# A change to a kernel

A Trainium2 kernel in Tile. Each change is traced through the code before it is run; then its result is given, and at the end why.

## The inputs

From the reference program:

~~~python
D_MODEL = 2048
BATCH = 1
SEQ = 256
DEPTH = 1
GRID_W = 64
MEM_LEN = 256
ATT_HEAD_DIM = 128
ATT_WIDTH = D_MODEL // 2
ATT_HEADS = ATT_WIDTH // ATT_HEAD_DIM
ATT_KV_HEADS = 2
Q_BLOCK = 128
ROPE_THETA = 10000.0
ML_WIDTH = D_MODEL - ATT_WIDTH
ML_HEADS = 4
ML_V_DIM = ML_WIDTH // ML_HEADS
ML_QK_DIM = ML_V_DIM // 2
ML_CHUNK = 64
MIX_WIDTH = ATT_WIDTH + ML_WIDTH
IN_SPLITS = (ATT_WIDTH, ATT_KV_HEADS * ATT_HEAD_DIM, ATT_KV_HEADS * ATT_HEAD_DIM,
             ML_HEADS * ML_QK_DIM, ML_HEADS * ML_QK_DIM, ML_WIDTH, ML_WIDTH,
             2 * ML_HEADS, 2 * ML_HEADS)
IN_TOTAL = sum(IN_SPLITS)
XA_HEADS = 4
XA_HEAD_DIM = D_MODEL // XA_HEADS
PEER_HEADS = 8
PEER_NKEYS = 128
PEER_EXPERTS = PEER_NKEYS * PEER_NKEYS
PEER_TOPK = 16
PEER_QDIM = 256
PEER_BLOCK = 128
ALPHA = (2.0 * DEPTH) ** 0.25
BETA = (8.0 * DEPTH) ** -0.25
LN_EPS = 1e-5
RMS_EPS = 1e-6
kernel_name = "hybrid_attn_mlstm_peer_encoder"
_first_inputs = setup_inputs
~~~

The reference program's inputs, by name, type and shape:

~~~text
x: float32 [1, 256, 2048]
mem: float32 [1, 256, 2048]
w_in: float32 [1, 2048, 4624]
b_igate: float32 [1, 2, 4]
b_fgate: float32 [1, 2, 4]
att_q_norm: float32 [1, 128]
att_k_norm: float32 [1, 128]
ml_norm: float32 [1, 1024]
w_out: float32 [1, 2048, 2048]
ln1_g: float32 [1, 2048]
ln1_b: float32 [1, 2048]
xa_wq: float32 [1, 2048, 2048]
xa_wk: float32 [1, 2048, 2048]
xa_wv: float32 [1, 2048, 2048]
xa_wo: float32 [1, 2048, 2048]
ln2_g: float32 [1, 2048]
ln2_b: float32 [1, 2048]
peer_wq: float32 [1, 2048, 2048]
peer_subkeys: float32 [1, 8, 2, 128, 128]
peer_u: float32 [1, 16384, 2048]
peer_v: float32 [1, 16384, 2048]
ln3_g: float32 [1, 2048]
ln3_b: float32 [1, 2048]
~~~

## The kernel

This version passes the check below. Parts that the changes do not touch are left out, as marked.

~~~python
import math
from collections import deque
from contextlib import ExitStack
import concourse.bass as bass
import concourse.tile as tile
from concourse import mybir
from concourse.masks import make_identity
# ... lines 8 to 13 stand in the diff
P = 128
T = 256
NT = 2
D = 2048
KT = D // P
ALPHA = 2.0 ** 0.25
LN_EPS = 1e-5
RMS_EPS = 1e-6
NEG = -1.0e30
# ... lines 23 to 28 stand in the diff
         dbg=None, nq=NQ):
    nc = tc.nc
    V, S, G, PE = nc.vector, nc.scalar, nc.gpsimd, nc.tensor
    dbg = dbg or {}
    def dump(name, ap):
        if name in dbg:
            nc.sync.dma_start(dbg[name], ap)
    ctx = ExitStack()
    def pool(name, bufs=1, space=None, stack=ctx):
        kw = {"space": space} if space is not None else {}
        return stack.enter_context(tc.tile_pool(name=name, bufs=bufs, **kw))
    PS = bass.MemoryType.PSUM
    cp = pool("const")
# ... lines 42 to 44 left out
    hi_p = pool("hi", 3)
    lo_p = pool("lo", 3)
    ps_tp = pool("ps_tp", 2, PS)
    ps_ms = pool("ps_ms", 2, PS)
    ps_pj = pool("ps_pj", 4, PS)
    dram = pool("dram", 1, bass.MemoryType.DRAM)
    def tp_tile(name):
        return ps_tp.tile([P, 512], F32, name=name, tag="tp")
    def ms_tile(name):
        return ps_ms.tile([P, 512], F32, name=name, tag="ms")
    def pj_tile(name):
        return ps_pj.tile([P, 512], F32, name=name, tag="pj")
    def raw_tile(name):
        return raw_p.tile([P, 2048], F32, name=name, tag="raw")
    S.preload_act_table_set("natural_log_exp_and_others")
    ident = cp.tile([P, P], F32, name="ident")
    make_identity(nc, ident)
    iota = cp.tile([P, P], F32, name="iota")
    G.iota(iota, [[1, P]], channel_multiplier=0, allow_small_or_imprecise_dtypes=True)
    eps_c = cp.tile([P, 2], F32, name="eps_c")
    G.memset(eps_c[:, 0:1], RMS_EPS)
    G.memset(eps_c[:, 1:2], LN_EPS)
    def copy_on(eng, dst, src):
        if eng == 0:
            S.copy(dst, src)
        else:
            V.tensor_copy(dst, src)
    def split(hi, lo, src):
        S.copy(hi, src)
        V.tensor_tensor(lo, src, hi.bitcast(F32), ALU.subtract)
    def rsqrt(dst, src, scale, eps_ap, tmp_pool, n, nm):
        v = tmp_pool.tile([P, n], F32, name=f"rsv_{nm}", tag=f"rsv{n}")
        t = tmp_pool.tile([P, n], F32, name=f"rst_{nm}", tag=f"rst{n}")
        V.tensor_scalar(v, src, scale, eps_ap, ALU.mult, ALU.add)
        S.activation(t, v, AF.Ln)
        S.activation(dst, t, AF.Exp, scale=-0.5)
        V.tensor_tensor(t, dst, dst, ALU.mult)
        V.tensor_tensor(t, t, v, ALU.mult)
        V.tensor_scalar(t, t, -0.5, 1.5, ALU.mult, ALU.add)
        V.tensor_tensor(dst, dst, t, ALU.mult)
    def new_op(p, nm):
        return (p.tile([P, KT, T], F32R, name=nm + "_h", tag="oph"),
                p.tile([P, KT, T], F32R, name=nm + "_l", tag="opl"))
    def op_chunk(op, src, kg, nm, parts=1):
        xs = raw_tile(f"{nm}s{kg}")[:, :1024].rearrange("p (k t) -> p k t", k=4)
        n = 4 // parts
        for i in range(parts):
            k = slice(i * n, i * n + n)
            nc.sync.dma_start(xs[:, k, :], src[kg][:, k, :])
            ko = slice(kg * 4 + i * n, kg * 4 + i * n + n)
            split(op[0][:, ko, :], op[1][:, ko, :], xs[:, k, :])
    def proj_gen(op, w, width, nm, consumer, ps_tile=None, before=None):
        ps = [(ps_tile or pj_tile)(f"{nm}_ps{t}") for t in range(NT)]
        for kg in range(4):
            if before is not None:
                before(kg)
            raw = raw_tile(f"{nm}_r{kg}").rearrange("p (k c) -> p k c", k=4)[:, :, :width]
            if before is not None and kg == 0:
                for k2 in range(4):
                    nc.scalar.dma_start(raw[:, k2, :], w[kg][:, k2, :])
            else:
                nc.sync.dma_start(raw, w[kg])
            for k2 in range(2):
                hi = hi_p.tile([P, 1024], F32R, name=f"{nm}_h{kg}{k2}", tag="hi")
                lo = lo_p.tile([P, 1024], F32R, name=f"{nm}_l{kg}{k2}", tag="lo")
                hv = hi.rearrange("p (k c) -> p k c", k=2)[:, :, :width]
                lv = lo.rearrange("p (k c) -> p k c", k=2)[:, :, :width]
                if before is not None and kg == 0:
                    for kk in range(2):
                        split(hv[:, kk, :], lv[:, kk, :], raw[:, 2 * k2 + kk, :])
                else:
                    split(hv, lv, raw[:, 2 * k2:2 * k2 + 2, :])
                for kk in range(2):
                    k = kg * 4 + k2 * 2 + kk
                    st, sp = k == 0, k == KT - 1
                    for t in range(NT):
                        s = slice(t * P, (t + 1) * P)
                        PE.matmul(ps[t][:, :width], op[0][:, k, s], hv[:, kk, :], start=st, stop=False)
                        PE.matmul(ps[t][:, :width], op[1][:, k, s], hv[:, kk, :], start=False, stop=False)
                    for t in range(NT):
                        s = slice(t * P, (t + 1) * P)
                        PE.matmul(ps[t][:, :width], op[0][:, k, s], lv[:, kk, :], start=False, stop=sp)
            if kg == 3:
                late.append(lambda: consumer(ps))
            yield
    late = deque()
    side = deque()
    def flush():
        while late:
            late.popleft()()
    def step(n, q=side, fl=True):
        if fl:
            flush()
        while n > 0 and q:
            if next(q[0], "end") == "end":
# ... lines 140 to 142 left out
    def proj(*a, n=0, **k):
        g = proj_gen(*a, **k)
        for i, _ in enumerate(g):
            step(n, fl=i < 3)
    def proj_pair(a, b, lead):
        ga, gb = proj_gen(*a), proj_gen(*b)
        for g, n in ((ga, lead), (gb, lead), (ga, 4 - lead), (gb, 4 - lead)):
            for _ in range(n):
                next(g)
                flush()
# ... lines 153 to 163 left out
    hA = acc_p.tile([P, NT, D], F32, name="hA", tag="acc")
# ... lines 165 to 169 left out
    G.memset(mva[:, :, :, 256:257], 1.0)
    def to_hA(c0):
        def f(ps):
            for t in range(NT):
                copy_on(t, hA[:, t, c0:c0 + 512], ps[t])
        return f
    def softmax_rows(sp, p, nblk, scale, nm):
        mx = ap2x.tile([P, nblk], F32, name=f"mx{nm}", tag=f"mx{nblk}")
        ls = ap2x.tile([P, nblk], F32, name=f"ls{nm}", tag=f"ls{nblk}")
        V.tensor_reduce(mx, sp, AX.X, ALU.max)
        V.tensor_scalar(mx, mx, -scale, None, ALU.mult)
        for j in range(nblk):
            S.activation(p[:, j, :], sp[:, j, :], AF.Exp, bias=mx[:, j:j + 1], scale=scale,
                         accum_out=ls[:, j:j + 1])
        V.reciprocal(ls, ls)
        for j in range(nblk):
            V.tensor_scalar(p[:, j, :], p[:, j, :], ls[:, j:j + 1], None, ALU.mult)
    ap2x = ap2
    def rope(parts, heads, nm):
        nh_ = len(heads)
        ss = ap_.tile([P, NT, nh_], F32, name=f"ss{nm}")
        for tt in range(NT):
            for i, h in enumerate(heads):
                scr = ap2.tile([P, 256], F32, name=f"sq{nm}{tt}{h}", tag="sq")
                S.activation(scr[:, :P], hA[:, tt, h * P:(h + 1) * P], AF.Square,
                             accum_out=ss[:, tt, i:i + 1])
            yield
        rs = ap_.tile([P, NT, nh_], F32, name=f"rs{nm}")
        rsqrt(rs.rearrange("p a b -> p (a b)"), ss.rearrange("p a b -> p (a b)"),
              1.0 / P, eps_c[:, 0:1], ap_, NT * nh_, nm)
        for tt in range(NT):
            i0 = 0
            for h0, nh, w_ in parts:
                qv = hA[:, tt, h0 * P:(h0 + nh) * P].rearrange("p (h f) -> p h f", h=nh)
                V.tensor_tensor(qv, qv, rs[:, tt, i0:i0 + nh].unsqueeze(2).to_broadcast([P, nh, P]), ALU.mult)
# ... lines 205 to 209 left out
                for g_ in range(2):
                    for hf in range(2):
                        G.tensor_tensor(t6[:, :, g_, hf, :], q6[:, :, g_, 1 - hf, :],
                                        s6[:, g_, hf, :].unsqueeze(1).to_broadcast([P, nh, 32]), ALU.mult)
                V.tensor_tensor(t1, qv, tabc[:, w_, tt].unsqueeze(1).to_broadcast([P, nh, P]), ALU.mult)
                V.tensor_tensor(qv, t1, t2, ALU.add)
                i0 += nh
                yield
    kT = ap_.tile([P, 2, T], F32, name="kT")
    def gqa(hps):
        def heads_T(dst, h0, nm):
            tp = tp_tile(nm)
# ... lines 222 to 230 left out
        for hp in hps:
# ... lines 232 to 236 left out
            for tt in range(NT):
                sp = ms_tile(f"gsp{hp}{tt}")
# ... lines 239 to 261 left out
    def mgates():
# ... lines 263 to 266 left out
        rows = raw_tile("gate_rows")
        li, lf, b = (rows[:4, i * 512:(i + 1) * 512].rearrange("p (a b) -> p a b", a=2) for i in range(3))
        zz = rows[:4, 1536:1536 + T]
        for dst, c0 in ((li, 0), (lf, 8)):
# ... lines 271 to 305 left out
        G.affine_select(msk[:, 0, :], msk[:, 0, :], pattern=[[1, P]], compare_op=ALU.is_ge, fill=NEG,
                        base=0, channel_multiplier=-1)
        G.affine_select(msk[:, 1, :], msk[:, 1, :], pattern=[[-1, P]], compare_op=ALU.is_ge, fill=NEG,
                        base=0, channel_multiplier=1)
# ... lines 310 to 313 left out
    def mlstm(h):
# ... lines 315 to 322 left out
        for st in range(2):
# ... lines 324 to 329 left out
        for d in range(2):
            bc = tp_tile(f"mbc{h}{d}")
            PE.matmul(bc[:, :T], sel[:, h, :], nM[:, d, :], start=True, stop=True)
            dd = ap2.tile([P, 3, P], F32, name=f"mD{h}{d}", tag="mD")
# ... lines 334 to 364 left out
    def mlstm_out():
        hm, mss = ml["hm"], ml["mss"]
        rs = ap_.tile([P, NT, 4], F32, name="mrs")
# ... lines 368 to 374 left out
        for kp in range(4):
# ... lines 376 to 380 left out
            sl = slice(8 + kp * 2, 10 + kp * 2)
# ... lines 382 to 385 left out
        S.activation(tmp, tmp, AF.Exp, scale=-1.0)
        S.activation(tmp, tmp, AF.Ln, bias=1.0)
# ... lines 388 to 400 left out
    def c_g(ps):
        for t in range(NT):
            V.tensor_copy(gt[:, t, :], ps[t][:, 248:264])
        side.append(mgates())
        for t in range(NT):
            sig(t, slice(776, 1024), ps[t][:, 0:248])
    def c_mo(c0, w):
        def f(ps):
            for t in range(NT):
                sig(t, slice(c0, c0 + w), ps[t][:, :w])
        return f
    def small_loads():
        nc.scalar.dma_start(mlrow[:, :1024], ml_norm.to_broadcast([P, 1024]))
        nc.scalar.dma_start(lnc, lncol)
        csr = raw_tile("csr")
# ... lines 416 to 419 left out
        nc.scalar.dma_start(grow[:, 0, :], att_q_norm.to_broadcast([P, P]))
        nc.scalar.dma_start(grow[:, 1, :], att_k_norm.to_broadcast([P, P]))
        nc.scalar.dma_start(bgate[:, 0:8], b_igate.rearrange("o a b -> o (a b)").to_broadcast([P, 8]))
        nc.scalar.dma_start(bgate[:, 8:16], b_fgate.rearrange("o a b -> o (a b)").to_broadcast([P, 8]))
        for w_ in range(2):
            V.tensor_tensor(tabc[:, w_], cs[:, 0], grow[:, w_].unsqueeze(1).to_broadcast([P, NT, P]), ALU.mult)
            for hf in range(2):
                dst = tabs[:, w_].rearrange("p n (g h f) -> p n g h f", g=2, h=2)
                sn = cs[:, 1].rearrange("p n (g h f) -> p n g h f", g=2, h=2)
                gr = grow[:, w_].rearrange("p (g h f) -> p g h f", g=2, h=2)
                for n in range(NT):
                    V.tensor_tensor(dst[:, n, :, hf, :], sn[:, n, :, hf, :], gr[:, :, 1 - hf, :], ALU.mult)
# ... lines 432 to 438 left out
    late.append(lambda: side.extend([rope(((8, 2, 1), (0, 4, 0)), (8, 9, 0, 1, 2, 3), "a"), gqa((0, 1))]))
    proj(xop, w_inA[1], 512, "p1", to_hA(512), n=3)
    late.append(lambda: side.extend([rope(((4, 4, 0),), (4, 5, 6, 7), "b"), gqa((2, 3))]))
# ... lines 442 to 444 left out
    late.append(lambda: side.extend([mlstm(0), mlstm(1)]))
    proj(xop, w_inA[6], 512, "p6", c_mv(2), n=4)
    late.append(lambda: side.extend([mlstm(2), mlstm(3)]))
# ... lines 448 to 458 left out
    res = acc_p.tile([P, NT, D], F32, name="res1", tag="acc")
    for tt in range(NT):
        nc.sync.dma_start(res[:, tt, :], x[0, tt * P:(tt + 1) * P, :])
    def add_res(bn, blk):
        def f(ps):
            c = slice(blk * 512, (blk + 1) * 512)
            for t in range(NT):
                V.scalar_tensor_tensor(res[:, t, c], res[:, t, c], ALPHA, ps[t], ALU.mult, ALU.add)
                V.bn_stats(bn[:, t, blk, :], res[:, t, c])
        return f
    def ln_stats(bn, nm, pl):
        mv = pl.tile([P, NT, 2], F32, name=f"mv{nm}", tag="lnmv")
        rs = pl.tile([P, NT], F32, name=f"lrs{nm}", tag="lnrs")
        nb = pl.tile([P, NT], F32, name=f"lnb{nm}", tag="lnnb")
        for t in range(NT):
            V.bn_aggr(mv[:, t, :], bn[:, t])
        rsqrt(rs, mv[:, :, 1], 1.0, eps_c[:, 1:2], pl, NT, f"ln{nm}")
        V.scalar_tensor_tensor(nb, mv[:, :, 0], -1.0, rs, ALU.mult, ALU.mult)
        return rs, nb, mv
    def ln_to_op(op, bn, li_, nm, pl, pl2):
        rs, nb, mv = ln_stats(bn, nm, pl)
        for blk in range(4):
            c = slice(blk * 512, (blk + 1) * 512)
            S.activation(res[:, 0, c], res[:, 0, c], AF.Identity, bias=nb[:, 0:1], scale=rs[:, 0:1])
            V.tensor_scalar(res[:, 1, c], res[:, 1, c], rs[:, 1:2], nb[:, 1:2], ALU.mult, ALU.add)
            for kp in range(2):
                tp = tp_tile(f"{nm}tp{blk}{kp}")
                tm = pl2.tile([P, 2, T], F32, name=f"{nm}tm{blk}{kp}", tag="lntm")
                k0 = blk * 4 + kp * 2
                for j in range(2):
                    for tt in range(NT):
                        PE.transpose(tp[:, j * T + tt * P:j * T + (tt + 1) * P],
                                     res[:, tt, (k0 + j) * P:(k0 + j + 1) * P], ident)
                for j in range(2):
                    V.tensor_scalar(tm[:, j, :], tp[:, j * T:(j + 1) * T],
                                    lnc[:, 2 * li_, k0 + j:k0 + j + 1], lnc[:, 2 * li_ + 1, k0 + j:k0 + j + 1],
                                    ALU.mult, ALU.add)
                hv, lv = op[0][:, k0:k0 + 2, :], op[1][:, k0:k0 + 2, :]
                S.copy(hv, tm)
                V.tensor_tensor(lv, tm, hv.bitcast(F32), ALU.subtract)
    def ln_res(g_row, b_row, nm):
        gr = raw_tile(f"{nm}g")
        br = raw_tile(f"{nm}b")
        nc.sync.dma_start(gr, g_row.to_broadcast([P, D]))
        nc.sync.dma_start(br, b_row.to_broadcast([P, D]))
        for t in range(NT):
            G.tensor_tensor(res[:, t, :], res[:, t, :], gr, ALU.mult)
            G.tensor_tensor(res[:, t, :], res[:, t, :], br, ALU.add)
# ... lines 507 to 511 left out
    flush()
# ... lines 513 to 518 left out
    cv = cr_.tile([P, NT, D], F32, name="cv")
    def block_T(dst, ps, nm):
        kb = cr2.tile([P, NT, 512], F32, name=f"kb{nm}", tag="kb")
        for t in range(NT):
            copy_on(t, kb[:, t, :], ps[t])
        for kp in range(2):
            tp = tp_tile(f"{nm}btp{kp}")
            for j in range(2):
                for tt in range(NT):
                    PE.transpose(tp[:, j * T + tt * P:j * T + (tt + 1) * P],
# ... lines 529 to 540 left out
    flush()
    ln_res(ln1_g, ln1_b, "l1r")
    oop = new_op(opA_p, "oT")
    def cross_head(h):
        def f(ps):
            qT = cr2.tile([P, 4, T], F32, name=f"cqT{h}", tag="cqT")
            block_T(qT, ps, f"q{h}")
            sp = ms_tile(f"csp{h}")
            for tt in range(NT):
                for k in range(4):
                    PE.matmul(sp[:, tt * T:(tt + 1) * T], qT[:, k, tt * P:(tt + 1) * P], ckT[:, h * 4 + k, :],
                              start=k == 0, stop=k == 3)
            p = cr2.tile([P, 2, T], F32, name=f"cp{h}", tag="cp")
            softmax_rows(sp.rearrange("p (a b) -> p a b", a=2), p, 2, 512 ** -0.5, f"c{h}")
            tp = tp_tile(f"cpt{h}")
            for sc in range(2):
                for tt in range(NT):
                    PE.transpose(tp[:, sc * T + tt * P:sc * T + (tt + 1) * P],
                                 p[:, tt, sc * P:(sc + 1) * P], ident)
            pT = cr2.tile([P, 2, T], F32, name=f"cpT{h}", tag="cpT")
            S.copy(pT.rearrange("p a b -> p (a b)"), tp)
            for kp in range(2):
                o = ms_tile(f"co{h}{kp}")
                for j in range(2):
                    c0 = h * 512 + (kp * 2 + j) * P
                    for sc in range(2):
                        PE.matmul(o[:, j * T:(j + 1) * T], cv[:, sc, c0:c0 + P], pT[:, sc, :],
                                  start=sc == 0, stop=sc == 1)
                sl = slice(h * 4 + kp * 2, h * 4 + kp * 2 + 2)
                split(oop[0][:, sl, :], oop[1][:, sl, :], o.rearrange("p (a b) -> p a b", a=2))
# ... lines 571 to 573 left out
    flush()
# ... lines 575 to 577 left out
    proj(*wx[2])
    proj(*wx[3])
    flush()
    x2op = new_op(opB_p, "x2T")
    ln_to_op(x2op, bn2, 1, "l2", cr_, cr2)
    dump("x2_h", x2op[0].bitcast(F32))
    dump("x2_l", x2op[1].bitcast(F32))
    st2.close()
    st1.close()
    stU = ExitStack()
    ghp = pool("gh", min(LEAD, nq), None, stU)
    sm_ = pool("small", 1, None, stU)
    gd = dram.tile([P, 16, P, 16], F32, name="gate_dram")
# ... lines 591 to 597 stand in the diff
    slT = ta.tile([P, 3, T], F32, name="slT")
    tvs = [ta.tile([P, 16, 16], F32, name=f"tv{t}") for t in range(NT)]
    tis = [ta.tile([P, 16, 16], U32, name=f"ti{t}") for t in range(NT)]
    def top16(vals, idx, src, scratch):
        V.max(vals[:, 0:8], src)
        V.max_index(idx[:, 0:8], vals[:, 0:8], src)
        V.match_replace(scratch, vals[:, 0:8], src, -3.0e38)
        V.max(vals[:, 8:16], scratch)
        V.max_index(idx[:, 8:16], vals[:, 8:16], scratch)
    def topk1(blk, tt, sS):
        for j in range(4):
            scr = ta2.tile([P, P], F32, name=f"scr{blk}{tt}{j}", tag="scr")
            top16(tvs[tt][:, blk * 4 + j, :], tis[tt][:, blk * 4 + j, :], sS[:, j, :], scr)
            if j % 2:
                yield
    def c_pq(blk):
        def f(ps):
            qbT = raw_tile(f"pqb{blk}")
# ... lines 616 to 619 left out
            for kp in range(2):
                tp = tp_tile(f"pqtp{blk}{kp}")
                for j in range(2):
                    for tt in range(NT):
                        PE.transpose(tp[:, j * T + tt * P:j * T + (tt + 1) * P],
                                     qb[:, tt, (kp * 2 + j) * P:(kp * 2 + j + 1) * P], ident)
                copy_on(0, qT[:, kp * 2:kp * 2 + 2, :], tp.rearrange("p (a b) -> p a b", a=2))
            for tt in range(NT):
                sp = ms_tile(f"pss{blk}{tt}")
                for j in range(4):
                    PE.matmul(sp[:, j * P:(j + 1) * P], qT[:, j, tt * P:(tt + 1) * P], skT[:, blk * 4 + j, :],
                              start=True, stop=True)
                sS = ta2.tile([P, 4, P], F32, name=f"psS{blk}{tt}", tag="psS")
                S.copy(sS.rearrange("p a b -> p (a b)"), sp)
                side.append(topk1(blk, tt, sS))
        return f
# ... lines 636 to 642 stand in the diff
                S.activation(g[:, t, :], h[t], AF.Gelu)
# ... lines 644 to 650 stand in the diff
        V.tensor_copy(tf, tis[tt])
        tvv = tvs[tt].rearrange("p (h c) a -> p h c a", c=2)
        tff = tf.rearrange("p (h c) a -> p h c a", c=2)
        for hp in range(4):
            pos = ta2.tile([P, 2, 16], U32, name=f"pos{tt}{hp}", tag="pos")
            for j in range(2):
                h = hp * 2 + j
                cand = ta2.tile([P, 16, 16], F32, name=f"cand{tt}{h}", tag="cand")
                V.tensor_tensor(cand, tvv[:, h, 0, :].unsqueeze(2).to_broadcast([P, 16, 16]),
                                tvv[:, h, 1, :].unsqueeze(1).to_broadcast([P, 16, 16]), ALU.add)
                scr = ta2.tile([P, 256], F32, name=f"scc{tt}{h}", tag="scc")
                top16(bS[:, h, :], pos[:, j, :], cand.rearrange("p a b -> p (a b)"), scr)
                yield
            ab = ta2.tile([P, 2, 2, 16], U32, name=f"ab{tt}{hp}", tag="ab")
# ... lines 665 to 668 left out
            for c, dst in ((0, iF), (1, jF)):
                eq = ta2.tile([P, 32, 16], F32, name=f"eq{tt}{hp}{c}", tag="eq", bufs=1)
                V.tensor_tensor(eq, abf[:, c].rearrange("p h k -> p (h k)").unsqueeze(2).to_broadcast([P, 32, 16]),
                                iota[:, :16].unsqueeze(1).to_broadcast([P, 32, 16]), ALU.is_equal)
                for j in range(2):
                    ev = eq[:, j * 16:(j + 1) * 16, :]
                    G.tensor_tensor(ev, ev, tff[:, hp * 2 + j, c, :].unsqueeze(1).to_broadcast([P, 16, 16]),
                                    ALU.mult)
                V.tensor_reduce(dst[:, hp * 2:hp * 2 + 2, :].rearrange("p h k -> p (h k)"), eq, AX.X, ALU.add)
            yield
        mxs = ta2.tile([P, HEADS], F32, name=f"mxs{tt}", tag="mxs")
        V.tensor_copy(mxs, bS[:, :, 0])
        V.tensor_tensor(bS, bS, mxs.unsqueeze(2).to_broadcast([P, HEADS, 16]), ALU.subtract)
        S.activation(bS, bS, AF.Exp)
        V.tensor_reduce(mxs, bS, AX.X, ALU.add)
        V.reciprocal(mxs, mxs)
        V.tensor_tensor(bS, bS, mxs.unsqueeze(2).to_broadcast([P, HEADS, 16]), ALU.mult)
        tp = tp_tile(f"sltp{tt}")
        for i, src in enumerate((iF, jF, bS)):
            PE.transpose(tp[:, i * P:(i + 1) * P], src.rearrange("p h k -> p (h k)"), ident)
        V.tensor_copy(slT[:, :, tt * P:(tt + 1) * P], tp[:, :3 * P].rearrange("p (a b) -> p a b", a=3))
        yield
    def gates(tt):
        pend = deque()
        def finish():
            tch, t4, stg, ohs = pend.popleft()
            gp = (tp_tile if t4 % 2 else ms_tile)(f"gp{tch}_{t4}")
            for t1, (ohj, ohi) in enumerate(ohs):
                PE.matmul(gp[:, t1 * P:(t1 + 1) * P], ohj, ohi, start=True, stop=True)
            S.copy(stg[:, :, t4 * 4:(t4 + 1) * 4].rearrange("p i t -> p t i"),
                   gp.rearrange("p (t i) -> p t i", t=4))
            if t4 == 3:
                nc.sync.dma_start(gd[:, tch], stg)
        for tch in range(tt * 8, tt * 8 + 8):
            stg = stgp.tile([P, P, 16], F32, name=f"stg{tch}", tag="stg")
            for t4 in range(4):
                ohs = []
                for t1 in range(4):
                    t = tch * 16 + t4 * 4 + t1
                    ohj = toh.tile([P, P], F32, name=f"ohj{t}", tag="ohj")
                    ohi = toh.tile([P, P], F32, name=f"ohi{t}", tag="ohi")
                    V.tensor_scalar(ohj, iota, slT[:, 1, t:t + 1], slT[:, 2, t:t + 1], ALU.is_equal, ALU.mult)
                    if t1 % 2:
                        S.activation(ohi, iota, AF.Abs, bias=slT[:, 0, t:t + 1], scale=-1.0)
                        S.activation(ohi, ohi, AF.Relu, bias=1.0, scale=-1.0)
                    else:
                        V.tensor_scalar(ohi, iota, slT[:, 0, t:t + 1], None, ALU.is_equal)
                    ohs.append((ohj, ohi))
                pend.append((tch, t4, stg, ohs))
                if len(pend) > 1:
                    finish()
# ... lines 720 to 725 stand in the diff
    def lead_step(n, k):
        step(n)
        if not side and late_gates[0] < NT:
            side2.append(gates(late_gates[0]))
            late_gates[0] += 1
            if late_gates[0] < NT:
                side.append(topk2(late_gates[0]))
        step(k, side2)
# ... lines 734 to 846 stand in the diff
            r = res[:, t, c]
            if blk > 1 - t:
                V.scalar_tensor_tensor(r, r, mv[:, 0:1], gr[:, c], ALU.subtract, ALU.mult)
                V.scalar_tensor_tensor(r, r, rs, br[:, c], ALU.mult, ALU.add)
            else:
                S.activation(r, r, AF.Identity, bias=nb, scale=rs)
# ... lines 853 to 876 stand in the diff
_OUTS = [((1, 256, 2048), 'float32')]
def _rope_tables():
    import numpy as np
    t = np.arange(256)
    inv = (np.float32(10000.0) ** (-np.arange(32, dtype=np.float32) / np.float32(32))).astype(np.float32)
    ang_r = (t // 64).astype(np.float32)[:, None] * inv
    ang_c = (t % 64).astype(np.float32)[:, None] * inv
    cos = np.concatenate([np.cos(ang_r), np.cos(ang_r), np.cos(ang_c), np.cos(ang_c)], 1)
    sin = np.concatenate([-np.sin(ang_r), np.sin(ang_r), -np.sin(ang_c), np.sin(ang_c)], 1)
    return cos.astype(np.float32), sin.astype(np.float32)
def _layout(inputs):
    import numpy as np
# ... lines 889 to 907 left out
    r["peer_uT"] = a["peer_u"][0].reshape(NQ, 512, 4, 4, P).transpose(0, 2, 4, 3, 1)
    r["peer_v"] = a["peer_v"][0].reshape(NQ, 2, 2, P, 2, 1024).transpose(0, 4, 1, 3, 2, 5)
    for n in ("ln3_g", "ln3_b"):
# ... lines 911 to 913 left out
def kernel(**inputs):
# ... lines 915 to 921 left out
    for name, a in _layout(inputs).items():
        arrays[f"in_{name}_dram"] = a
        args.append(nc.dram_tensor(f"in_{name}_dram", a.shape, _mybir.dt.from_np(a.dtype), kind="ExternalInput").ap())
    for i, (shape, dtype) in enumerate(_OUTS):
        dt = _mybir.dt.from_np(_np.dtype(dtype))
        args.append(nc.dram_tensor(f"out_{i}_dram", shape, dt, kind="ExternalOutput").ap())
# ... lines 928 to 930 left out
    got = tuple(r.results[0][f"out_{i}_dram"] for i in range(len(_OUTS)))
    return got[0]
~~~

## The check

Each version is built for the chip and then run in the instruction-level simulator with its race detector on. The run must end, and the outputs must be finite and agree with the reference within bounds. A version can fail by a data race, a semaphore race, a deadlock, NaN or inf, wrong values, a read of memory that it has not written, or a refusal by the build. The simulator fills memory that was never written with NaN and refuses most reads of bytes that still belong to an earlier tile. Tile gives a tile its slot at its first write; tiles of one tag take their slots in the order in which the code first writes them, while other ready work may be reordered; a deadlock over slots is found when the kernel is built.

## Change 1, to the kernel above

~~~diff
--- before.py
+++ after.py
@@ -8,6 +8,8 @@
 F32 = mybir.dt.float32
 F32R = mybir.dt.float32r
 U32 = mybir.dt.uint32
+I32 = mybir.dt.int32
+BF16 = mybir.dt.bfloat16
 AF = mybir.ActivationFunctionType
 ALU = mybir.AluOpType
 AX = mybir.AxisListType
@@ -23,6 +25,13 @@
 HEADS = 8
 NQ = 32
 LEAD = 11
+VPACE = 4.6
+ROW = 258
+FAR = 65536.0
+CAPS = (53, 32, 32)
+BASE = (0, CAPS[0], CAPS[0] + CAPS[1])
+PLACES = sum(CAPS) * P
+STAGES = ((40, (13, 7, 7)), (72, (25, 14, 14)), (96, (34, 19, 19)), (112, (40, 23, 23)), (128, CAPS))
 def body(tc, x, xT, memT, w_inA, w_inB, b_igate, b_fgate, att_q_norm, att_k_norm, ml_norm, w_out,
          ln1_g, ln1_b, xa_wq, xa_wk, xa_wv, xa_wo, ln2_g, ln2_b, lncol,
          peer_wq, subkeysT, peer_uT, peer_v, ln3_g, ln3_b, cos_t, sin_t, out,
@@ -591,7 +600,7 @@
     stA = ExitStack()
     ta = pool("topA", 1, None, stA)
     ta2 = pool("topA2", 2, None, stA)
-    toh = pool("toh", 10, None, stA)
+    toh = pool("toh", 8, None, stA)
     stgp = pool("stg", 2, None, stA)
     skT = raw_tile("skT").rearrange("p (h k) -> p h k", h=16)
     nc.sync.dma_start(skT, subkeysT)
@@ -636,7 +645,7 @@
     for blk in range(4):
         proj(x2op, peer_wq[blk], 512, f"pq{blk}", c_pq(blk), n=1)
     ghs = {}
-    def Ugen(q):
+    def Ugen(q, early=True):
         def done(h):
             g = ghp.tile([P, NT, 512], F32, name=f"gh{q}", tag="gh")
             for t in range(NT):
@@ -644,7 +653,7 @@
             ghs[q] = g
             if q == nq - 1:
                 tc.keep_in_program_order(S.preload_act_table_set("natural_log_exp_and_others"))
-        return proj_gen(x2op, peer_uT[q], 512, f"u{q}", done, ps_tile=pj_tile if q < LEAD else ms_tile)
+        return proj_gen(x2op, peer_uT[q], 512, f"u{q}", done, ps_tile=pj_tile if early else ms_tile)
     def topk2(tt):
         iF, jF, bS = (ta2.tile([P, HEADS, 16], F32, name=f"{n}{tt}", tag=n) for n in ("iF", "jF", "bS"))
         tf = ta2.tile([P, 16, 16], F32, name=f"tf{tt}", tag="tf", bufs=1)
@@ -720,6 +729,36 @@
                 yield
         while pend:
             finish()
+    before_m = sm_.tile([P, P], BF16, name="before_m")
+    ones_m = sm_.tile([P, P], BF16, name="ones_m")
+    G.memset(ones_m, 1.0)
+    tri = raw_tile("tri")[:, :P]
+    G.memset(tri, 1.0)
+    G.affine_select(tri, tri, pattern=[[1, P]], compare_op=ALU.is_gt, fill=0.0, base=0, channel_multiplier=-1)
+    V.tensor_copy(before_m, tri)
+    zero8 = sm_.tile([P, 8], F32, name="zero8")
+    G.memset(zero8, 0.0)
+    run0 = sm_.tile([P, 3], F32, name="run0")
+    need = sm_.tile([P, len(STAGES), 3], F32, name="need")
+    chk = sm_.tile([P, len(STAGES), 3], F32, name="chk")
+    for k in range(3):
+        G.memset(run0[:, k:k + 1], BASE[k] * P - FAR)
+        for n, (_, tiles) in enumerate(STAGES):
+            G.memset(need[:, n, k:k + 1], (BASE[k] + tiles[k]) * P - FAR)
+    vat = sm_.tile([P, 4 * NQ, ROW - T], I32, name="vat")
+    G.iota(vat.rearrange("p (q ip ii) w -> p q ip ii w", ip=2, ii=2),
+           [[1024, NQ], [256, 2], [1, 2], [512, 2]], base=0, channel_multiplier=2)
+    idx = sm_.tile([P, 4 * NQ], U32, name="idx")
+    table = dram.tile([PLACES, ROW], F32, name="table")
+    dense = [dram.tile([P, 4, T], F32, name=f"dense{q}") for q in range(NQ)]
+    res_d = dram.tile([P, NT, D], F32, name="res_d")
+    zr = raw_tile("zr")[:, :ROW]
+    G.memset(zr, 0.0)
+    def zero_list(k):
+        lo, hi = STAGES[-2][1][k], CAPS[k]
+        r0 = (BASE[k] + lo) * P
+        nc.sync.dma_start(table[r0:r0 + (hi - lo) * P, :].rearrange("(p r) w -> p r w", p=P),
+                          zr.unsqueeze(1).to_broadcast([P, hi - lo, ROW]))
     side2 = deque()
     late.append(lambda: side.append(topk2(0)))
     late_gates = [0]
@@ -734,113 +773,152 @@
     for q in range(min(LEAD, nq)):
         if q == min(LEAD, nq) - 2:
             ln_res(ln2_g, ln2_b, "l2r")
+        if 2 <= q < 5:
+            zero_list(q - 2)
         for i, _ in enumerate(Ugen(q)):
             lead_step(1, 2 if q < 5 else 4)
     while side or side2:
         lead_step(1, 2)
     dump("slT", slT)
     stA.close()
+    nc.sync.dma_start(res_d, res)
     stV = ExitStack()
-    gp_ = pool("gate", 2, None, stV)
-    aop = pool("aop", 2, None, stV)
-    atp = pool("at", 2, None, stV)
+    rowp = pool("rows", 2, None, stV)
+    arp = pool("ar", 3, None, stV)
+    ahp = pool("ah", 3, None, stV)
+    vp = pool("vrows", 5, None, stV)
+    rtp = pool("route", 2, None, stV)
     Gt = {}
-    am = {}
+    run = [run0]
+    scat = []
+    covered = [0]
+    sync_data = mybir.DependencyInfo(mybir.DependencyClass.Sync, mybir.DependencyReason.DATA)
+    def route(g):
+        gg = raw_tile(f"G{g}").rearrange("p (c i t) -> p c i t", c=16, i=8)
+        nc.sync.dma_start(gg, gd[:, :, g * 8:g * 8 + 8, :])
+        Gt[g] = gg
+        cnt = rtp.tile([P, NT, 8], F32, name=f"cnt{g}", tag="cnt")
+        V.tensor_reduce(cnt, gg.rearrange("p (n c) i t -> p n i c t", n=NT), AX.XY, ALU.max)
+        V.tensor_scalar(cnt, cnt, 0.0, None, ALU.is_gt)
+        M = rtp.tile([P, 3, 8], BF16, name=f"M{g}", tag="M")
+        V.tensor_tensor(M[:, 0], cnt[:, 0], cnt[:, 1], ALU.mult)
+        V.tensor_tensor(M[:, 1:3], cnt, M[:, 0].unsqueeze(1).to_broadcast([P, NT, 8]), ALU.subtract)
+        pp = tp_tile(f"pp{g}")
+        Mf = M.rearrange("p k i -> p (k i)")
+        PE.matmul(pp[:, 0:24], before_m, Mf, start=True, stop=True)
+        PE.matmul(pp[:, 24:48], ones_m, Mf, start=True, stop=True)
+        inc = rtp.tile([P, 3, 8], F32, name=f"inc{g}", tag="inc")
+        for k in range(3):
+            V.tensor_tensor_scan(inc[:, k], pp[:, 24 + 8 * k:32 + 8 * k], zero8, run[0][:, k:k + 1], ALU.add, ALU.add)
+        end = rtp.tile([P, 3], F32, name=f"end{g}", tag="end")
+        V.tensor_copy(end, inc[:, :, 7])
+        run[0] = end
+        for n, (rows, _) in enumerate(STAGES):
+            if rows == 8 * g + 8:
+                V.tensor_copy(chk[:, n], inc[:, :, 7])
+        V.tensor_tensor(inc.rearrange("p k i -> p (k i)"), inc.rearrange("p k i -> p (k i)"), pp[:, 24:48], ALU.subtract)
+        V.tensor_tensor(inc.rearrange("p k i -> p (k i)"), inc.rearrange("p k i -> p (k i)"), pp[:, 0:24], ALU.add)
+        V.tensor_tensor(inc, inc, M, ALU.mult)
+        pf = rtp.tile([P, 8], F32, name=f"pf{g}", tag="pf")
+        V.tensor_reduce(pf, inc.rearrange("p k i -> p i k"), AX.X, ALU.add)
+        V.tensor_scalar(idx[:, g * 8:g * 8 + 8], pf, FAR, None, ALU.add)
     def Agen(q):
         if q % 2 == 0:
-            gg = gp_.tile([P, 16, 8, 16], F32, name=f"G{q}", tag="G")
-            nc.sync.dma_start(gg, gd[:, :, q * 4:q * 4 + 8, :])
-            Gt[0] = gg
-        gg = Gt[0]
-        ah = aop.tile([P, 4, T], F32R, name=f"ah{q}", tag="ah")
-        al = aop.tile([P, 4, T], F32R, name=f"al{q}", tag="al")
+            route(q // 2)
+        gg = Gt[q // 2]
+        r = rowp.tile([P, 4, ROW], F32, name=f"row{q}", tag="row")
+        V.tensor_copy(r[:, :, T:ROW].bitcast(I32), vat[:, 4 * q:4 * q + 4, :])
         for b in range(2):
             tp = tp_tile(f"ta{q}_{b}")
             for a in range(2):
                 for t in range(NT):
                     PE.transpose(tp[:, a * T + t * P:a * T + (t + 1) * P],
                                  ghs[q][:, t, (2 * b + a) * P:(2 * b + a + 1) * P], ident)
-            at = atp.tile([P, 2, T], F32, name=f"at{q}_{b}", tag="at")
-            i0 = (q % 2) * 4 + 2 * b
             for a in range(2):
-                V.tensor_tensor(at[:, a, :].rearrange("p (c t) -> p c t", c=16),
+                V.tensor_tensor(r[:, 2 * b + a, :T].rearrange("p (c t) -> p c t", c=16),
                                 tp[:, a * T:(a + 1) * T].rearrange("p (c t) -> p c t", c=16),
-                                gg[:, :, i0 + a, :], ALU.mult)
-            sl = slice(2 * b, 2 * b + 2)
-            S.copy(ah[:, sl, :], at)
-            V.tensor_tensor(al[:, sl, :], at, ah[:, sl, :].bitcast(F32), ALU.subtract)
-        am[q] = (ah, al)
+                                gg[:, :, (q % 2) * 4 + 2 * b + a, :], ALU.mult)
+            yield
         ghs.pop(q)
-    def Vhalf(q, half):
-        free = q >= nq - LEAD and half == 1
-        o = [[(ms_tile if free and t == 0 else pj_tile)(f"o{t}{c}_{q}{half}") for c in range(2)] for t in range(NT)]
-        ah, al = am[q]
-        for ip in range(2):
-            v = raw_tile(f"v{q}_{half}_{ip}").rearrange("p (i d) -> p i d", i=2)
-            nc.sync.dma_start(v, peer_v[q, half, ip])
-            for ii in range(2):
-                a = ip * 2 + ii
-                vh = hi_p.tile([P, 1024], F32R, name=f"vh{q}{half}{a}", tag="hi")
-                vl = lo_p.tile([P, 1024], F32R, name=f"vl{q}{half}{a}", tag="lo")
-                S.copy(vh, v[:, ii, :])
-                V.tensor_tensor(vl, v[:, ii, :], vh.bitcast(F32), ALU.subtract)
-                st, sp = a == 0, a == 3
-                for t in range(NT):
-                    s = slice(t * P, (t + 1) * P)
-                    for c in range(2):
-                        dd = slice(c * 512, (c + 1) * 512)
-                        PE.matmul(o[t][c], ah[:, a, s], vh[:, dd], start=st, stop=False)
-                        PE.matmul(o[t][c], al[:, a, s], vh[:, dd], start=False, stop=False)
-                for t in range(NT):
-                    s = slice(t * P, (t + 1) * P)
-                    for c in range(2):
-                        dd = slice(c * 512, (c + 1) * 512)
-                        PE.matmul(o[t][c], ah[:, a, s], vl[:, dd], start=False, stop=sp)
-        for t in range(NT):
-            for c in range(2):
-                dd = slice(half * 1024 + c * 512, half * 1024 + (c + 1) * 512)
-                if q == 0:
-                    V.scalar_tensor_tensor(res[:, t, dd], res[:, t, dd], ALPHA, o[t][c], ALU.mult, ALU.add)
-                else:
-                    V.tensor_tensor(res[:, t, dd], res[:, t, dd], o[t][c], ALU.add)
-                if q == nq - 1:
-                    V.bn_stats(bn3[:, t, half * 2 + c, :], res[:, t, dd])
-    def Vlast(q):
-        ah, al = am[q]
-        o = [[(ms_tile if t == 0 else pj_tile)(f"o{t}{c}_last") for c in range(2)] for t in range(NT)]
-        spare = gp_.tile([P, 2, 1024], F32R, name="vspare", tag="G")
-        hl = []
-        for ip in range(2):
-            v = raw_tile(f"v{q}_1_{ip}").rearrange("p (i d) -> p i d", i=2)
-            nc.sync.dma_start(v, peer_v[q, 1, ip])
-            for ii in range(2):
-                if not hl:
-                    vh, vl = spare[:, 0, :], spare[:, 1, :]
-                else:
-                    vh = hi_p.tile([P, 1024], F32R, name=f"vhl{ip}{ii}", tag="hi")
-                    vl = lo_p.tile([P, 1024], F32R, name=f"vll{ip}{ii}", tag="lo")
-                split(vh, vl, v[:, ii, :])
-                hl.append((vh, vl))
-        order = [(a, c) for a in range(2) for c in range(2)] + [(a, c) for c in range(2) for a in (2, 3)]
-        for t in range(NT):
-            s = slice(t * P, (t + 1) * P)
-            for a, c in order:
-                vh, vl = hl[a]
-                dd = slice(c * 512, (c + 1) * 512)
-                for i, (l, r) in enumerate(((ah, vh), (al, vh), (ah, vl))):
-                    tc.keep_in_program_order(PE.matmul(o[t][c], l[:, a, s], r[:, dd], start=a == 0 and i == 0,
-                                                       stop=a == 3 and i == 2))
-            for c in range(2):
-                dd = slice(1024 + c * 512, 1024 + (c + 1) * 512)
-                V.tensor_tensor(res[:, t, dd], res[:, t, dd], o[t][c], ALU.add)
-                V.bn_stats(bn3[:, t, 2 + c, :], res[:, t, dd])
-            ln_out(t)
-    def ln_out(t):
-        mv = sm_.tile([P, 2], F32, name=f"mvo{t}")
-        rs = sm_.tile([P, 1], F32, name=f"rso{t}")
-        nb = sm_.tile([P, 1], F32, name=f"nbo{t}")
+        nc.sync.dma_start(dense[q], r[:, :, :T])
+        for a in range(4):
+            i = 4 * q + a
+            ins = G.indirect_dma_start(out=table, out_offset=bass.IndirectOffsetOnAxis(ap=idx[:, i:i + 1], axis=0),
+                                       in_=r[:, a, :], in_offset=None, bounds_check=PLACES - 1, oob_is_err=False)
+            tc.declare_no_dep(ins.ins, group="table", reason="places of their own")
+            tc.add_to_no_dep_group("table", ins.ins)
+            scat.append(ins.ins)
+        yield
+    bn3 = sm_.tile([P, NT, 4, 6], F32, name="bn3")
+    v_rows = peer_v.rearrange("q h a p b d -> (q h a p b) d")
+    def Vstage(n, lo, hi):
+        order = []
+        for k in range(3):
+            m = hi[k] - lo[k]
+            for s in range(lo[k], hi[k], 2):
+                w = min(2, hi[k] - s)
+                at = (s - lo[k] + 0.5 * w) / m
+                order.append((0.8 * at if k == 1 else 0.2 + 0.8 * at if k == 2 else 0.05 + 0.9 * at, k, s, w))
+        order.sort()
+        first, last = {}, {}
+        for x, (_, k, s, w) in enumerate(order):
+            for t in ((0, 1) if k == 0 else (k - 1,)):
+                first.setdefault(t, (k, s))
+                last[t] = (k, s + w - 1)
+        fin = n == len(STAGES) - 1
+        for half in range(2):
+            o = [[pj_tile(f"o{n}{half}{t}{c}") for c in range(2)] for t in range(NT)]
+            for _, k, s0, w in order:
+                nm = f"{n}{half}{k}{s0}"
+                ar = arp.tile([P, 2, ROW], F32, name=f"ar{nm}", tag="ar")[:, :w]
+                r0 = (BASE[k] + s0) * P
+                ins = nc.sync.dma_start(ar, table[r0:r0 + w * P, :].rearrange("(g p) w -> p g w", p=P))
+                for x in scat[covered[0]:]:
+                    tc.add_manual_dep(ins.ins, x.name, sync_data, reason="rows of the table")
+                covered[0] = len(scat)
+                tc.add_to_no_dep_group("table", ins.ins)
+                c0, cw = ((0, T), (0, P), (P, P))[k]
+                ah = ahp.tile([P, 2, T], F32R, name=f"ah{nm}", tag="ah")
+                al = ahp.tile([P, 2, T], F32R, name=f"al{nm}", tag="al")
+                split(ah[:, :w, :cw], al[:, :w, :cw], ar[:, :, c0:c0 + cw])
+                for a in range(w):
+                    v = vp.tile([P, 1024], F32, name=f"v{nm}{a}", tag="v")
+                    G.indirect_dma_start(out=v, out_offset=None, in_=v_rows,
+                                         in_offset=bass.IndirectOffsetOnAxis(
+                                             ap=ar[:, a, T + half:T + half + 1].bitcast(U32), axis=0),
+                                         bounds_check=4 * NQ * 2 * P - 1, oob_is_err=False)
+                    vh = hi_p.tile([P, 1024], F32R, name=f"vh{nm}{a}", tag="hi")
+                    vl = lo_p.tile([P, 1024], F32R, name=f"vl{nm}{a}", tag="lo")
+                    split(vh, vl, v)
+                    ts = (0, 1) if k == 0 else (k - 1,)
+                    for i, (l, r) in enumerate(((ah, vh), (al, vh), (ah, vl))):
+                        for t in ts:
+                            l_ = l[:, a, t * P:(t + 1) * P] if k == 0 else l[:, a, :P]
+                            for c in range(2):
+                                PE.matmul(o[t][c], l_, r[:, c * 512:(c + 1) * 512],
+                                          start=first[t] == (k, s0 + a) and i == 0,
+                                          stop=last[t] == (k, s0 + a) and i == 2)
+                    for t in ts:
+                        if last[t] == (k, s0 + a):
+                            add_out(t, half, o[t], n == 0, fin)
+                            if fin and half == 1:
+                                ln_out(t)
+                    yield 1.38 * len(ts)
+    def add_out(t, half, o, first, stats):
+        for c in range(2):
+            dd = slice(half * 1024 + c * 512, half * 1024 + (c + 1) * 512)
+            if first:
+                V.scalar_tensor_tensor(res[:, t, dd], res[:, t, dd], ALPHA, o[c], ALU.mult, ALU.add)
+            else:
+                V.tensor_tensor(res[:, t, dd], res[:, t, dd], o[c], ALU.add)
+            if stats:
+                V.bn_stats(bn3[:, t, half * 2 + c, :], res[:, t, dd])
+    def ln_out(t, nm=""):
+        mv = sm_.tile([P, 2], F32, name=f"mvo{nm}{t}")
+        rs = sm_.tile([P, 1], F32, name=f"rso{nm}{t}")
+        nb = sm_.tile([P, 1], F32, name=f"nbo{nm}{t}")
         V.bn_aggr(mv, bn3[:, t])
-        rsqrt(rs, mv[:, 1:2], 1.0, eps_c[:, 1:2], sm_, 1, f"o{t}")
+        rsqrt(rs, mv[:, 1:2], 1.0, eps_c[:, 1:2], sm_, 1, f"o{nm}{t}")
         V.scalar_tensor_tensor(nb, mv[:, 0:1], -1.0, rs, ALU.mult, ALU.mult)
         for blk in range(4):
             c = slice(blk * 512, (blk + 1) * 512)
@@ -853,24 +931,84 @@
                 G.tensor_tensor(r, r, gr[:, c], ALU.mult)
                 G.tensor_tensor(r, r, br[:, c], ALU.add)
             nc.sync.dma_start(out[0, t * P:(t + 1) * P, c], r)
-    bn3 = sm_.tile([P, NT, 4, 6], F32, name="bn3")
-    for q in range(nq):
-        ug = Ugen(q + LEAD) if q + LEAD < nq else iter(())
-        if q == 0:
-            Agen(q)
-        for half in range(2):
-            if half == 1 and q + 1 < nq:
-                Agen(q + 1)
-            if q == nq - 1 and half == 1:
-                gr, br = raw_tile("l3g"), raw_tile("l3b")
-                nc.sync.dma_start(gr, ln3_g.to_broadcast([P, D]))
-                nc.sync.dma_start(br, ln3_b.to_broadcast([P, D]))
-                Vlast(q)
+    done_u, done_a, st_n = [LEAD], [0], [0]
+    cur_a, cur_v = [None], [None]
+    credit = [0.0]
+    def a_step(n):
+        while n > 0:
+            if cur_a[0] is None:
+                if done_a[0] >= min(done_u[0], nq):
+                    return
+                cur_a[0] = Agen(done_a[0])
+            if next(cur_a[0], "end") == "end":
+                cur_a[0] = None
+                done_a[0] += 1
             else:
-                Vhalf(q, half)
-            next(ug, None)
-            next(ug, None)
-        flush()
+                n -= 1
+    def v_step(us):
+        credit[0] = min(credit[0] + us, 12.0)
+        while credit[0] > 0:
+            if cur_v[0] is None:
+                if st_n[0] == len(STAGES) or 4 * done_a[0] < STAGES[st_n[0]][0]:
+                    return
+                lo = STAGES[st_n[0] - 1][1] if st_n[0] else (0, 0, 0)
+                cur_v[0] = Vstage(st_n[0], lo, STAGES[st_n[0]][1])
+                st_n[0] += 1
+            got = next(cur_v[0], None)
+            if got is None:
+                cur_v[0] = None
+            else:
+                credit[0] -= got
+    for q in range(LEAD, nq):
+        for i, _ in enumerate(Ugen(q, cur_v[0] is None and st_n[0] == 0)):
+            flush()
+            a_step(3)
+            v_step(VPACE)
+        done_u[0] = q
+    flush()
+    done_u[0] = nq
+    gr, br = raw_tile("l3g"), raw_tile("l3b")
+    nc.sync.dma_start(gr, ln3_g.to_broadcast([P, D]))
+    nc.sync.dma_start(br, ln3_b.to_broadcast([P, D]))
+    while done_a[0] < nq:
+        a_step(3)
+        v_step(4.0)
+    e = len(STAGES) - 1
+    V.tensor_tensor(chk[:, :e], chk[:, :e], need[:, :e], ALU.is_lt)
+    V.tensor_tensor(chk[:, e], chk[:, e], need[:, e], ALU.is_gt)
+    over = sm_.tile([P, 1], F32, name="over")
+    V.tensor_reduce(over, chk, AX.XY, ALU.max)
+    flag = sm_.tile([P, 1], I32, name="flag")
+    V.tensor_copy(flag, over)
+    while cur_v[0] is not None or st_n[0] < len(STAGES):
+        v_step(12.0)
+    more = nc.values_load(flag[0:1, 0:1], min_val=0, max_val=1)
+    with tc.If(more > 0):
+        for t in range(NT):
+            nc.sync.dma_start(res[:, t, :], res_d[:, t, :])
+        for q in range(nq):
+            r = rowp.tile([P, 4, ROW], F32, name=f"rowx{q}", tag="row")
+            nc.sync.dma_start(r[:, :, :T], dense[q])
+            ah = hi_p.tile([P, 4, T], F32R, name=f"ahx{q}", tag="hi")
+            al = lo_p.tile([P, 4, T], F32R, name=f"alx{q}", tag="lo")
+            split(ah, al, r[:, :, :T])
+            for half in range(2):
+                o = [[pj_tile(f"x{q}{half}{t}{c}") for c in range(2)] for t in range(NT)]
+                for a in range(4):
+                    v = vp.tile([P, 1024], F32, name=f"vx{q}{half}{a}", tag="v")
+                    nc.sync.dma_start(v, peer_v[q, half, a // 2][:, a % 2, :])
+                    vh = hi_p.tile([P, 1024], F32R, name=f"vhx{q}{half}{a}", tag="hi")
+                    vl = lo_p.tile([P, 1024], F32R, name=f"vlx{q}{half}{a}", tag="lo")
+                    split(vh, vl, v)
+                    for i, (l, rr) in enumerate(((ah, vh), (al, vh), (ah, vl))):
+                        for t in range(NT):
+                            for c in range(2):
+                                PE.matmul(o[t][c], l[:, a, t * P:(t + 1) * P], rr[:, c * 512:(c + 1) * 512],
+                                          start=a == 0 and i == 0, stop=a == 3 and i == 2)
+                for t in range(NT):
+                    add_out(t, half, o[t], q == 0, q == nq - 1)
+        for t in range(NT):
+            ln_out(t, "x")
     stV.close()
     stU.close()
     ctx.close()
~~~

### Trace

1. The diff in order.
   - Constants: `VPACE`, `ROW`, `FAR`, `CAPS`, `BASE`, `STAGES`.
   - Pool `toh` goes from 10 to 8 buffers.
   - `Ugen` gains `early`, which picks tag `pj` or `ms`.
   - New `sm_` tiles (`before_m`, `ones_m`, `run0`, `need`, `chk`, `vat`, `idx`) and new DRAM tiles (`table`, `dense`, `res_d`).
   - `zero_list` runs at q = 2..4.
   - `route` and `Agen` compact rows and scatter them into `table`.
   - `Vstage` holds four `pj` tiles per half and uses `hi`/`lo`.
   - A paced loop replaces the fixed one, and a `tc.If` fallback follows.

2. Index arithmetic of `route`. `tri` keeps ones where j - p > 0, so `before_m[k, m]` is 1 for m > k, and the matmul counts earlier partitions. The scan carries `run[0]`, starting at `BASE[k]*P - FAR`. Subtracting the column total and adding the rank leaves place - 65536. Multiplying by M and adding `FAR` gives the place, or 65536 for an unselected expert. That exceeds `PLACES - 1` = 117*128 - 1 = 14975, so the row is dropped. All values are exact in fp32. The scan reads one PSUM tensor plus `zero8` in SBUF, and the subtract and add each read one PSUM tensor, within the one-PSUM-input limit.

3. `vat`: v row = q*1024 + h*512 + a*256 + p*2 + b. The iota has steps 1024, 256, 1, 512 and multiplier 2, over (q, ip, ii, w). These match, with w as the half.

4. Table rows: are they written before `ar` reads them? `zero_list` covers 40..53, 23..32 and 23..32. Earlier places come only from scatters. Each read takes manual Sync edges on `scat[covered[0]:]`; earlier scatters were waited on by an earlier read on the same issuing engine. The zero DMAs are outside the group, so their ordering stays tracked. Whether 13+7+7 tiles are full after 40 rows depends on data: an even spread gives about 16, 9.3 and 9.3. This leaves a data condition, not a visible fault.

5. `raw` slots: `G{g}` is one 2048-float tile. `gr` and `br` then hold two more while the last `G` tile, `G15`, takes its slot, so three slots suffice. The count of `raw_p` is left out; the old tail also held `gr` and `br` while v tiles were loaded.

6. Pacing of `a_step(3)`. `Agen` yields twice in the b loop and once at the end, three in all. Call 1 uses those three and returns. Call 2 receives "end", sets `done_a` to 1, and takes three yields of Agen(1). So after call m, `done_a` = m - 1. Each `Ugen` yields four times: q=11 makes calls 1-4, q=12 calls 5-8, q=13 calls 9-12. At call 11, which is kg=2 of q=13, `done_a` becomes 10. Agen(10) may start because `done_u[0]` is 12.

7. At call 11 `v_step` tests `4 * done_a[0] < STAGES[st_n[0]][0]`, 40 < 40, false. Stage 0 therefore begins inside Ugen(13). That generator was created with `cur_v[0] is None and st_n[0] == 0`, true at the time, so its two accumulators are `pj` tiles. They were first written at kg=0 and cannot be released before kg=3 ends and `done` reads them.

8. Question: do six `pj` tiles fit in `pool("ps_pj", 4, PS)`? U13 holds two. U12's consumer was emitted by the `flush()` after its last yield, so its slots come free. Two slots remain for o[0][0], o[0][1], o[1][0], o[1][1]. The third new `pj` tile must wait for U13. That is harmless only if U13 can finish without V.

9. What V emits at call 11. Credit has been capped at 12. The order keys are 0.8*(1/7) = 0.114 for k=1 s=0; 0.05+0.9/13 = 0.119 for k=0 s=0; 0.05+0.9*3/13 = 0.258 for k=0 s=2. Then 0.314 for k=2 and 0.343 for k=1 s=2. Costs are 1.38, 1.38, 2.76, 2.76, 2.76, 2.76; credit goes to 10.62, 9.24, 6.48, 3.72, 0.96, -1.8. Six row tiles are emitted, each with one `hi` and one `lo` tile.

10. Slots of those six, with three buffers in `hi`. Row tiles 1 and 2 (k=1) write only o[0][0] and o[0][1], which get the two free banks, so they finish. Row tile 3 (k=0) has `ts = (0, 1)`. Its matmuls to o[0] run, then the first to o[1][0] needs a `pj` slot and waits for U13. Its `vh` and `vl` stay held. Row tiles 4 and 5 also target o[1] and take the other two `hi` slots. Row tile 6 cannot get one.

11. U13's kg=3 follows in the code: after call 11 the loop resumes the generator, which allocates `hi_p.tile(... tag="hi")` twice and the matching `lo` tiles. First writes of one tag follow code order, so these stand behind row tile 6. Can other ready work get past? U13's kg=3 matmuls read exactly those unfilled tiles, so reordering on TensorE does not help.

12. The loop closes: o[1][0] waits for a `pj` slot of U13; U13's `pj` waits for the Gelu after kg=3; kg=3 waits for a `hi` slot; the `hi` slots wait for row tiles 3 to 5; those wait for o[1][0]. Could `early` have switched to `ms`? It is evaluated only when a `Ugen` is created, so only q=14 onward uses `ms`. The old kernel kept every U at q >= LEAD on `ms`, which avoided this.

13. Remaining places. In the fallback, `ahx` fits a `hi` slot: 4*256 = 1024 floats. It holds one of three slots while `vhx` cycles through the others, so it advances. `ar` (3) and `ah` (3) hold the three pairs of call 11. The last store of `out` in the `If` follows the first through tracked access.

14. Weighing: the riskiest data condition is step 4, but it would need a run. The slot cycle of steps 7 to 12 depends on no data and on no schedule, and is found when slots are assigned. The forecast is a deadlock at build.

Verdict before the run: it deadlocks (chance of passing: 7 in 100).

### Result

The version deadlocked.

~~~text
DeadlockException: Deadlock detected!
Tile u14_r3_11414 (needed by I-11415, InstDMACopy from kernel.py::115) is waiting for a slot of tag 'raw' of pool 'raw' (bufs=5); all of that tag's slots are held by G6_11168, u13_r3_11012, u14_r0_11134, u14_r1_11260, u14_r2_11340.
Tile row15_12278 (needed by I-12279, InstTensorCopy from kernel.py::830) is waiting for a slot of tag 'row' of pool 'rows' (bufs=2); all of that tag's slots are held by row13_11535, row14_11902.
Tile o0010_10884 (needed by I-10936, InstMatmult from kernel.py::898) is waiting for a slot of tag 'pj' of pool 'ps_pj' (bufs=4); all of that tag's slots are held by o0000_10882, o0001_10883, u13_ps0_10644, u13_ps1_10645.
Tile vh00021_10996 (needed by I-10998, InstTensorCopy from kernel.py::82) is waiting for a slot of tag 'hi' of pool 'hi' (bufs=3); all of that tag's slots are held by vh00000_10930, vh00001_10950, vh00020_10976.
Tile ah0012_11114 (needed by I-11116, InstTensorCopy from kernel.py::82) is waiting for a slot of tag 'ah' of pool 'ah' (bufs=3); all of that tag's slots are held by ah0000_10922, ah0002_10968, ah0020_11080.
Tile v00040_11240 (needed by I-11243, InstDMACopy from kernel.py::886) is waiting for a slot of tag 'v' of pool 'vrows' (bufs=5); all of that tag's slots are held by v00021_10992, v00120_11118, v00121_11220, v00200_11084, v00201_11098.
Tile ar0022_11394 (needed by I-11395, InstDMACopy from kernel.py::875) is waiting for a slot of tag 'ar' of pool 'ar' (bufs=3); all of that tag's slots are held by ar0004_11234, ar0006_11314, ar0012_11112.
If the tiles on a line above must be live at the same time, raise bufs= for their tag or give some of them another tag.
  line 1066, in kernel: with _tile.TileContext(nc, schedule_with_timeline_sim=True) as tc:
~~~

## Trying a fix

Steps 7 to 12 found it: the message shows o0010 waiting for `pj` behind o0000, o0001, u13_ps0 and u13_ps1, while vh00000, vh00001 and vh00020 fill `hi`. Later U tiles need banks outside `pj`; `ms` is idle there, so the `early` argument is the place.

~~~diff
--- before.py
+++ after.py
@@ -961,5 +961,5 @@
                 credit[0] -= got
     for q in range(LEAD, nq):
-        for i, _ in enumerate(Ugen(q, cur_v[0] is None and st_n[0] == 0)):
+        for i, _ in enumerate(Ugen(q, False)):
             flush()
             a_step(3)
~~~

From q = 11 every U takes the two `ms` slots, free once the gates have drained and again after each consumer's flush. The four `pj` slots then serve only V, whose halves each end with `add_out` before the next begins. `hi` and `lo` tiles are used up before either generator yields, so code order has no cycle. Likeliest remaining risk: a data condition, stage 0 reading table tiles that 40 rows did not fill, or a race on `table` that the deadlock hid. Chance of passing: 66 in 100.

The patched version passed the check.

The run confirms that the build gets through and the outputs agree; it was not run on a chip. It does not show whether the 13, 7 and 7 tiles were full after 40 rows. The patch cures the fault. Moving U11 and U12 is more than the cycle needed: they give up their four-slot `pj` rotation for two `ms` slots, so U12's first matmul waits for U11's Gelu reads. Stage 0 can still open inside U13.

## Why change 1 failed

A tile's tag is fixed when its generator is created, so the choice must hold for as long as the tile lives. `cur_v[0] is None and st_n[0] == 0` describes only that moment, while `v_step` inside the same trip can open a stage. The rule comes from Tile giving slots to tiles of one tag in the order of their first writes. Before the change, `pj_tile if q < LEAD else ms_tile` put every U that ran beside V on `ms`.

On a chip. The build stops while the instructions are being ordered, so no program exists and nothing reaches a chip.

The trace in hindsight. Steps 6 to 12 hold and decided it. The credit still reaches 12 in the patched version (4.6, 9.2, then 13.8 capped), so the burst of six stays, harmless once all four accumulators can be placed. Step 5 rested on a left-out line for the size of `raw`; the message gives bufs=5. In step 4, "about 16, 9.3 and 9.3" is what uniform routing gives: 128 tokens with 8 * 16 picks each leave about 1/e of the 16384 experts unpicked in each half, so 40 tiles hold 40 * 0.632 * 0.632 = 16 picked by both halves and 40 * 0.632 * 0.368 = 9.3 picked by one half alone. Its doubt, whether 13, 7 and 7 tiles are full after 40 rows, stands unchanged in the patched version: a shortfall that later scatters filled before the reads would set `chk` and take the `tc.If` fallback, so the pass does not by itself show that the tiles were full after 40 rows.

To carry over. When a change picks a tile's tag from a flag read at generator creation, check whether the flag's condition can flip while that generator still holds its tiles, and count the tag's slots at that moment together with any second tag whose first writes are queued behind the newcomer.
